# A change to a kernel

A Trainium2 kernel in raw Bass. Each change is traced through the code before it is run; then its result is given, and at the end why.

## The inputs

From the reference program:

~~~python
D_MODEL = 1024
BATCH = 1
SEQ = 256
DEPTH = 1
MEM_LEN = 256
EPS = 1e-6
M_HEADS = 4
M_DV = D_MODEL // 8
M_DQK = M_DV // 2
M_CONV = 4
M_CHUNK = 64
A_HEADS = 8
A_KV_HEADS = 2
A_DH = 64
WINDOW = 128
A_BLOCK = 128
X_HEADS = 4
X_DH = D_MODEL // X_HEADS
P_HEADS = 8
P_NKEYS = 128
P_EXPERTS = P_NKEYS * P_NKEYS
P_KEY_DIM = 128
P_TOPK = 16
P_TOKEN_BLOCK = 128
IN_SIZES = (M_HEADS * M_DQK, M_HEADS * M_DQK, M_HEADS * M_DV, M_HEADS * M_DV, M_HEADS, M_HEADS,
            A_HEADS * A_DH, A_KV_HEADS * A_DH, A_KV_HEADS * A_DH)
P_IN = sum(IN_SIZES)
MIX_WIDTH = M_HEADS * M_DV + A_HEADS * A_DH
DEPTH_2 = 2
SB_HEADS = 8
SB_HEAD_DIM = 64
SB_WIDTH = SB_HEADS * SB_HEAD_DIM
RET_HEADS = 4
RET_HEAD_DIM = 128
RET_WIDTH = RET_HEADS * RET_HEAD_DIM
EVEN_IN = 3 * SB_WIDTH + 4 * RET_WIDTH
GLA_HEADS = 4
GLA_DK = 128
GLA_DV = 256
GLA_K_WIDTH = GLA_HEADS * GLA_DK
GLA_V_WIDTH = GLA_HEADS * GLA_DV
GLA_GATE_RANK = 16
GLA_GATE_TAU = 16.0
D_FF = 2816
CONV_WIDTH = 3
def setup_inputs(seed=0):
    out = dict(first_inputs(seed))
    for name, value in second_inputs(seed + 1).items():
        if name != "x":
            out[name + "_2"] = value
    return out
def setup_inputs(seed=0):
    import zlib
    import numpy as np
    out = dict(_drawn_inputs(seed))
    spreads = {}
    factors = {'conv_b': 3.36,
     'b_igate': 64.0,
     'g_mhead': 4.32,
     'sinks': 2.995,
     'g_cross': 8.0,
     'g_mem': 8.0,
     'g_ffn': 31.894,
     'sb_q_gain_2': 8.0,
     'sb_k_gain_2': 8.0,
     'ret_out_gain_2': 4.913,
     'gla_b_alpha_2': 3.21,
     'gla_out_gain_2': 20.23,
     'ffn_conv_b_2': 8.0,
     'ffn_norm_g_2': 3.973}
    for name, (base, spread) in spreads.items():
        noise = np.random.default_rng([zlib.crc32(name.encode()), seed]).standard_normal(out[name].shape)
        drawn = base * np.exp(spread * noise) if base else spread * noise
        out[name] = __import__('jax').numpy.asarray(drawn.astype(out[name].dtype))
    for name, factor in factors.items():
        out[name] = (out[name] * factor).astype(out[name].dtype)
    return out
~~~

## The kernel

This version passes the check below. Parts that the changes do not touch are left out, as marked.

~~~python
from contextlib import ExitStack
import numpy as np
import concourse.bass as bass
from concourse import mybir
F32 = mybir.dt.float32
F32R = mybir.dt.float32r
U32 = mybir.dt.uint32
I32 = mybir.dt.int32
ALU = mybir.AluOpType
ACT = mybir.ActivationFunctionType
AX = mybir.AxisListType.X
P = 128
D = 1024
T = 256
TB = T // P
KD = D // P
EPS = 1e-6
RAW = 3
HIGH = 3
LOW = 2
SLOT = KD * 256
HALF = 64
NEG = -3.0e38
MASKED = -1.0e30
PAIRS = 64
UNITS = 2 * P
UNIT = KD * P
RAW_U = 4
# ... lines 29 to 34 stand in the diff
           ("even", 14), ("even_out", 4), ("up0", 22), ("down0", 11),
           ("odd", 13), ("odd_out", 4), ("up1", 22), ("down1", 11)]
SLOT_OF = {}
for _name, _n in WEIGHTS:
    SLOT_OF[_name] = sum(n for _, n in WEIGHTS[:[w for w, _ in WEIGHTS].index(_name)])
N_SLOTS = sum(n for _, n in WEIGHTS)
BEFORE = SLOT_OF["even"]
COLS = {}
_c = 0
for _name, _n in [("g_mix", 8), ("g_cross", 8), ("g_mem", 8), ("g_ffn", 8), ("mix0", 8), ("ffn0", 8),
                  ("mix1", 8), ("ffn1", 8), ("g_final", 8), ("conv_w", 16), ("conv_b", 4), ("b_i", 1), ("b_f", 1),
                  ("sb_q", 1), ("sb_k", 1), ("cw0", 66), ("cb0", 22), ("cw1", 66), ("cb1", 22)]:
    COLS[_name] = (_c, _n)
    _c += _n
N_COLS = _c
ROWS = {}
_c = 0
for _name, _n in [("g_mhead", 512), ("sinks", 8), ("ret", 128), ("gla", 256)]:
    ROWS[_name] = (_c, _n)
    _c += _n
N_ROWS = _c
CONST = {}
_c = 0
for _name, _n in [("ident", 128), ("iota", 128)]:
    CONST[_name] = (_c, _n)
    _c += _n
N_KEPT = _c
for _name, _n in [("causal", 128), ("strict", 128), ("negstrict", 128),
                  ("negones", 128), ("band", 256), ("sel", 512), ("cos", 128), ("sin", 128), ("decay", 1024),
                  ("tri64", 128), ("blk64", 128), ("half", 2)]:
    CONST[_name] = (_c, _n)
    _c += _n
N_CONST = _c
def residual_turns(stage, n, first, begun=0):
    return [(stage, 2 - begun), (f"norm{n}", 1), (stage, 1), (f"norm{n}", 1), (stage, 1), (f"norm{n}", 1), (first, 1), (f"norm{n}", 1)]
SPREAD_AT = (20, 41)
def groups_of(q):
    done = [min(max(8 * (p - SPREAD_AT[0] - 1) // 5, 0), T // GROUP) for p in (q - 1, q)]
    return list(range(*done))
STEPS = 30
FIRST_STEPS = 4
WEIGHT = [9] * 2 + [11] * 4 + [9] * 2 + [11] * 2 + [13] + [7] * 2 + [8] * 2 + [7] * 4 + [8] * 2 + [8] + [13] * 6 + [3, 8]
_steps = [(0, s) for s in range(FIRST_STEPS, STEPS - 1)]
for _k in range(1, 4):
    _steps += [(_k, s) for s in range(4)] + [(_k - 1, STEPS - 1)] + [(_k, s) for s in range(4, STEPS - 1)]
# ... lines 80 to 86 stand in the diff
        _done += WEIGHT[_s[1]]
ROUTE[81].append(_steps[-1])
GATE_AT = [next(q for q in range(PAIRS) if (k, STEPS - 2) in ROUTE[2 * q] + ROUTE[2 * q + 1]) for k in range(4)]
def peer_turns():
    out = []
    for q in range(PAIRS):
        out += [("sel", 1)] * (q in SPREAD_AT) + [("A", 1)] + [("keys", 4)] * (q == 0)
        out += [("G", len(groups_of(q)))] if groups_of(q) else []
    return out + [("peer", 4)]
TURNS = ([("norm0", 4), ("w_qk", 2), ("w_gk", 1), ("spread0", 1), ("w_aq", 2), ("w_av", 1), ("wscore", 6), ("w_v", 1), ("avT", 1), ("mcols", 1),
          ("mrow", 2), ("norm1", 4), ("w_v", 1), ("w_o", 1), ("mscore", 4), ("w_o", 1), ("spread1", 1), ("xk", 1), ("mout", 4),
          ("xk", 1), ("wT", 8), ("xk", 1), ("wout", 2), ("xk", 1), ("hmT", 2), ("xv", 1)]
         + [("res0", 2), ("norm2", 1), ("res0", 1), ("norm2", 1), ("res0", 1), ("norm2", 1), ("xv", 1), ("norm2", 1), ("xq", 1)]
         + [("xq", 3), ("xscore", 4), ("xv", 2), ("xT", 4), ("xout", 4)] + residual_turns("res1", 3, "pq")
         + [("pq", 1), ("spread3", 1), ("pq", 3), ("keys", 4), ("pq", 3)] + peer_turns()
         + [("norm4", 4), ("even", 6), ("sbT", 4), ("even", 1), ("sbz0", 4), ("even", 3), ("sbR0", 4), ("retT", 4), ("sbz1", 4),
            ("even", 1), ("rscore", 3), ("", 5), ("rscore", 1), ("even", 1), ("rout", 1), ("", 5), ("rout", 1), ("", 2),
            ("even", 1), ("sbR1", 4), ("", 1), ("even", 1), ("", 1), ("sbout", 1), ("rT", 2), ("sbout", 1)]
         + residual_turns("res2", 5, "up0")
         + [("up0", 1), ("spread5", 1), ("up0", 20), ("res3", 4), ("norm6", 2), ("odd", 1), ("norm6", 2), ("ga", 1), ("odd", 1), ("spread6", 1),
            ("gx", 2), ("odd", 2), ("cum", 4), ("dec", 1), ("odd", 2), ("glaT", 4)]
         + 4 * [("gscore", 2), ("gstate", 2), ("odd", 1), ("gout", 2)] + [("odd", 2), ("gT", 2), ("res4", 1), ("gT", 2)]
         + residual_turns("res4", 7, "up1", 1)
         + [("up1", 1), ("spread7", 1), ("up1", 20), ("res5", 4)])
EVEN = [0, 1, 3, 4, 5, 6, 2]
PIECES = [1, 1, 4, 4, 1, 4, 2, 4]
SPREADS = [0, 1, 3, 5, 6, 7]
BEHIND = [0, 2, 3, 4, 5, 6, 7]
TURN_OF = {}
_seen = {}
_uses = [0] * 8
_c = 0
for _name, _n in TURNS:
    for _i in range(_n):
        if _name:
            TURN_OF[_name, _seen.get(_name, 0)] = (_c % 8, _uses[_c % 8])
            _seen[_name] = _seen.get(_name, 0) + 1
            _uses[_c % 8] += 1
        _c += 1
QUARTERS = [slice(i * SLOT // 4, (i + 1) * SLOT // 4) for i in range(4)]
class Steps:
    def __init__(self, eng, own):
        self.eng, self.own, self.n = eng, own, {}
    def __call__(self, ins, sem=None):
        sem = sem or self.own
        self.n[sem.name] = self.n.get(sem.name, 0) + 1
        ins.then_inc(sem, 1)
        self.eng.wait_ge(sem, self.n[sem.name])
def program(nc, t):
    with ExitStack() as ctx:
        def sb(name, shape, dt=F32):
            return ctx.enter_context(nc.sbuf_tensor(name, shape, dt))
        sems = {}
        def sem(name):
            if name not in sems:
                sems[name] = ctx.enter_context(nc.semaphore(name))
            return sems[name]
        ps = [ctx.enter_context(nc.psum_tensor(f"bank{b}", [P, 512], F32)) for b in range(8)]
        bank_full = [sem(f"bank_full{b}") for b in range(8)]
        bank_drained = [sem(f"bank_drained{b}") for b in range(8)]
        class Area:
            def __init__(self, at):
                self.at = at
            def beside(self, at, by):
                self.at += (at + by - self.at) % 128
            def __call__(self, name, *shape, dt=F32):
                self.at = -(-self.at // 8) * 8
                ap = nc.alloc_sbuf_tensor_at(name, [P, *shape], dt, offset=FIRST_BYTE + 4 * self.at)
                self.at += int(np.prod(shape))
                assert self.at <= WORDS, (name, self.at)
                return ap
        keep = Area(0)
        h = keep("h", TB, D)
        CROSSING_AT = keep.at
        keep.at += 64
        XH = keep.at
        xh = keep("xh", KD, T, dt=F32R)
# ... lines 164 to 171 left out
        RAW_AT = keep.at
# ... lines 173 to 253 left out
        raw_u = Area(RAW_AT)("raw_u", RAW_U, UNIT)
        aside = Area(RAW_AT + RAW_U * UNIT)
# ... lines 256 to 264 left out
        hi_u = units("hi_u", HIGH_U, UNIT, dt=F32R)
        lo_u = units("lo_u", LOW_U, UNIT, dt=F32R)
# ... lines 267 to 274 left out
        lo_up = crossing("lo_up", UNIT, dt=F32R)
# ... lines 276 to 284 left out
        def low_unit(u):
            return lo_u[:, (u + 1) % LOW_U, :] if u <= P else lo_up[:, :] if u % 2 else lo_u[:, 0, :]
# ... lines 287 to 305 left out
        sbL = e4("sbL", 4, 384)
        sbR = sbA
        rs = sq4[:, :, :].rearrange("p b d -> p (b d)")[:, D:2 * D].rearrange("p (h b d) -> p h b d", h=4, b=2)
        rW = Area(XH)("rW", 4, 384)
        f5 = Area(ARENA2 + 128)
        gated_of = []
        for layer_, by in ((0, 0), (1, 0)):
            halves = Area(ARENA2)
            halves.beside(HIGH_AT, by)
            gated_of.append((halves(f"gh{layer_}", 22, T, dt=F32R), halves(f"gl{layer_}", 22, T, dt=F32R)))
        f5.at += 2 * 22 * T
        upad = f5("upad", 2, T + 2)
        fc = f5("fc", 2, T)
        fs = f5("fs", 2, T)
        gated = f5("gated", 2, T)
        o6 = Area(ARENA2)
        ov = [o6(f"ov{i}", TB, 512) for i in range(6)]
        gaT = o6("gaT", T)
        walpha = o6("walpha", 512)
        la = o6("la", TB, 512)
        lb = o6("lb", TB, 512)
        cumt = o6("cumt", TB, 512)
        sqx = Area(o6.at)("sqx", 8, T)
        eA = o6("eA", TB, 512)
        eB = o6("eB", TB, 512)
        qg = o6("qg", TB, 512)
        kg = o6("kg", TB, 512)
        kc = o6("kc", TB, 512)
        qgT = o6("qgT", 4, T)
        kgT = o6("kgT", 4, T)
        decT = small[:, 96:112]
        aP = o6("aP", 2, TB, P)
        state = o6("state", 2, 3, T)
        og = Area(ARENA2)("og", TB, D)
        normed = {0: (xh, xl), 1: (memh, meml), 2: (nh1, nl1), 3: (nh1, nl1), 4: halves_of[0], 5: halves_of[1], 6: halves_of[2], 7: halves_of[3]}
        gains = {0: "g_mix", 1: "g_mem", 2: "g_cross", 3: "g_ffn", 4: None, 5: "ffn0", 6: "mix1", 7: "ffn1"}
        def gain(n, k):
            return small[:, 312 + k:313 + k] if n == 4 else col(gains[n], k)
        block = ctx.enter_context(nc.Block())
        loaded = [sem(f"raw_loaded{s}") for s in range(RAW)]
        weights_used = sem("weights_used")
        params = sem("params_loaded")
        mem_loaded = sem("mem_loaded")
        S = sem
        def turn(stage, i):
            b, u = TURN_OF[stage, i]
            return ps[b], b, u
        @block.sync
        def _(sp):
            def weights(n):
                if RAW <= n < BEFORE or n >= BEFORE + RAW:
                    sp.wait_ge(S("weights_split"), n - RAW + 1)
                sp.dma_start(raw[:, n % RAW, :], t["weights"][n]).then_inc(loaded[n % RAW], 16)
            sp.dma_start(kept[:, 0:P], t["const"][:, 0:P]).then_inc(S("ident_loaded"), 16)
            for tb in range(TB):
                sp.dma_start(h[:, tb, :], t["x"][tb * P:(tb + 1) * P, :]).then_inc(S(f"x_loaded{tb}"), 16)
            for half in range(2):
                place = slice(half * SLOT // 2, (half + 1) * SLOT // 2)
                sp.dma_start(raw[:, 0, place], t["weights"][0][:, place]).then_inc(loaded[0] if half else S("first_loaded"), 16)
            weights(1)
            weights(2)
            sp.dma_start(kept[:, P:], t["const"][:, P:N_KEPT]).then_inc(S("iota_loaded"), 16)
            sp.dma_start(memx[:, :, :], t["mem"].rearrange("(b p) d -> p b d", p=P)).then_inc(mem_loaded, 16)
            weights(3)
            weights(4)
            sp.dma_start(const[:, :], t["const"][:, N_KEPT:]).then_inc(S("const_loaded"), 16)
            weights(5)
            sp.dma_start(rows[:, :], t["rows"][0:N_ROWS].partition_broadcast(P)).then_inc(S("rows_loaded"), 16)
            for n in range(6, BEFORE):
                weights(n)
            for u in range(UNITS):
                if u == UNITS - 4:
                    for i in range(2):
                        sp.wait_ge(S(f"aside{i}"), 16 * (PAIRS // 2))
                    sp.wait_ge(S("unit_used"), P + 2)
                    weights(BEFORE)
                if u < RAW_U:
# ... lines 383 to 388 stand in the diff
                    sp.wait_ge(S("unit_split"), UNITS - RAW_U + 2 * (n - BEFORE))
                weights(n)
            for half in range(2):
                for tb in range(TB):
                    b, u = TURN_OF["res5", 2 * half + tb]
                    sp.wait_ge(bank_drained[b], u + 1)
                    cols_ = slice(half * 512, (half + 1) * 512)
                    sp.dma_start(t["out"][tb * P:(tb + 1) * P, cols_], h[:, tb, cols_]).then_inc(S("stored"), 16)
            sp.wait_ge(S("stored"), 2 * 16 * TB)
        @block.gpsimd
        def _(pool):
# ... lines 400 to 405 stand in the diff
                    pool.wait_ge(bank_full[b], u + 1)
                for j in range(GROUP):
                    at = GROUP * g + j
                    pool.tensor_scalar(oh2[:, g % 2, j, :], cst("iota"), sel_T[:, 1, at:at + 1], None, ALU.is_equal)                        .then_inc(S("oh2_made"), 1)
            for g in range(T // GROUP):
                if g % (P // GROUP) == 0:
                    b, u = TURN_OF["sel", g // (P // GROUP)]
                    pool.wait_ge(bank_drained[b], u + 1)
                second_hots(g)
            b, u = TURN_OF["G", T // GROUP - 1]
            pool.wait_ge(bank_full[b], u + 1)
            for q in range(PAIRS):
                pool.wait_ge(S(f"aside{q % 2}"), 16 * (q // 2 + 1))
                if q >= 4:
                    pool.wait_ge(S("coef_made"), q - 3)
                pool.dma_start(a_in[:, q % 4, :], t["aside"][q]).then_inc(S(f"back{q % 4}"), 16)
                if q == 3:
                    b, u = TURN_OF["A", PAIRS - 1]
                    pool.wait_ge(bank_full[b], u + 1)
                    pool.dma_start(g_final[:, :], t["rows"][N_ROWS:].partition_broadcast(P)).then_inc(S("final_loaded"), 16)
            b, u = TURN_OF["peer", 3]
            pool.wait_ge(bank_full[b], u + 1)
            pool.dma_start(const[:, :], t["const"][:, N_KEPT:]).then_inc(S("const_back"), 16)
            pool.dma_start(rows[:, :], t["rows"][0:N_ROWS].partition_broadcast(P)).then_inc(S("rows_back"), 16)
            pool.wait_ge(S("odd_free"), 1)
            pool.dma_start(walpha[0:17, :], t["walpha"]).then_inc(S("walpha_loaded"), 16)
            pool.wait_ge(S("gla_means"), 1)
            for hd in (2, 3):
                for tb in range(TB):
                    x = og[:, tb, hd * T:(hd + 1) * T]
                    pool.tensor_tensor(x, x, row("gla"), ALU.mult).then_inc(S("gla_gained"), 1)
        @block.tensor
        def _(pe):
            cur = {}
            def open_(stage, i):
                bank, b, u = turn(stage, i)
                if u:
                    pe.wait_ge(bank_drained[b], u)
                cur["b"] = b
                return bank
            def close(ins):
                ins.then_inc(bank_full[cur["b"]], 1)
            def drained(stage, *which):
                for i in which:
                    _, b, u = turn(stage, i)
                    pe.wait_ge(bank_drained[b], u + 1)
            def slot(name, i, width=256, k=KD):
                n = SLOT_OF[name] + i
                pe.wait_ge(S("weights_split"), n + 1)
                return [w.rearrange("p (k n) -> p k n", k=k) for w in (whi[:, n % HIGH, :], wlo[:, n % LOW, :])]
            def freeing(ins):
                if cur.pop("free", False):
                    ins.then_inc(weights_used, 1)
                return ins
            def norm_T(n, src, i):
                bank = open_(f"norm{n}", i)
                for c in range(2):
                    for tb in range(TB):
                        a = (2 * i + c) * P
                        mm = pe.transpose(bank[:, c * T + tb * P:c * T + (tb + 1) * P], src[:, tb, a:a + P], ident)
                close(mm)
            def spread_roots(n):
                pe.wait_ge(S("diag_made"), 2 * (SPREADS.index(n) + 1))
                bank = open_(f"spread{n}", 0)
                for tb in range(TB):
                    mm = pe.matmul(bank[:, tb * P:(tb + 1) * P], ones[:, :], diag[:, tb, :], start=True, stop=True)
                close(mm)
            def three(out, lhs, rhs, first, last, skip=False):
                freeing(pe.matmul(out, lhs[0], rhs[0], start=first, stop=False, skip_group_check=skip))
                pe.matmul(out, lhs[0], rhs[1], start=False, stop=False, skip_group_check=skip)
                return pe.matmul(out, lhs[1], rhs[0], start=False, stop=last, skip_group_check=skip)
            def rows_of(n, i, bank, outs, w, src):
                drained(f"norm{n}", i)
                for out, lhs, rhs in outs:
                    for k in (2 * i, 2 * i + 1):
                        mm = three(out, lhs(w, src, k), rhs(w, src, k), k == 0 and out is outs[0][0], k == KD - 1, True)
                return mm
            def outs_T(bank):
# ... lines 484 to 681 left out
                    drained(stage, 3)
                    norm_T(n, h, 3)
                w = slot(*slot_of)
                bank = open_(first, 0)
                of = cur["b"]
                rows_of(n, 0, bank, outs(bank), w, normed[n])
                if not between:
                    drained(stage, 3)
                    norm_T(n, h, 3)
                for i in range(1, 4):
                    mm = rows_of(n, i, bank, outs(bank), w, normed[n])
                cur["b"] = of
                close(mm)
                free_slot()
            residual("res0", "out", 2, "xq", ("xq", 0), outs_T, between=lambda: chunk("xv", 1, "xv_b", 0, mem))
            for i in range(1, 4):
                chunk_T("xq", i, "xq", i, normed[2])
            drained("xk", 0, 1, 2, 3)
            for g in range(2):
                drained("xq", 2 * g, 2 * g + 1)
                for tb in range(TB):
                    bank = open_("xscore", 2 * g + tb)
                    for c in range(2):
                        hd = 2 * g + c
                        for dc in range(2):
                            mm = pe.matmul(bank[:, c * T:(c + 1) * T], xqT[:, 2 * hd + dc, tb * P:(tb + 1) * P],
                                           kxT[:, 2 * hd + dc, :], start=(dc == 0), stop=(dc == 1))
                    close(mm)
            for i in range(2):
                chunk("xv", 2 + i, "xv_c", i, mem)
            pe.wait_ge(S("cross_probs"), 2)
            for hd in range(4):
                bank = open_("xT", hd)
                for kb in range(2):
                    for tb in range(TB):
                        a = kb * T + tb * P
                        mm = pe.transpose(bank[:, a:a + P], xP[:, tb, hd, kb * P:(kb + 1) * P], ident)
                close(mm)
            for hd in range(4):
                drained("xv", hd)
                drained("xT", hd)
                bank = open_("xout", hd)
                for dc in range(2):
                    for kb in range(2):
                        a = hd * T + dc * P
                        mm = pe.matmul(bank[:, dc * T:(dc + 1) * T], vx[:, kb, a:a + P], xT[:, hd, kb, :],
                                       start=(kb == 0), stop=(kb == 1))
                close(mm)
            residual("res1", "xo", 3, "pq", ("pq", 0), outs_T, ready={2 * hd: [("xout", hd)] for hd in range(4)})
            def key_products(tb, part):
                pe.wait_ge(S("keys_loaded"), 16)
                drained("pq", *range(4 * part, 4 * part + 4))
                for g in (2 * part, 2 * part + 1):
                    bank = open_("keys", 4 * part + 2 * tb + g % 2)
                    for c in range(4):
                        lst = 4 * g + c
                        mm = pe.matmul(bank[:, c * P:(c + 1) * P], pqT[:, lst, tb * P:(tb + 1) * P],
                                       keysT[:, lst % 2, :], start=True, stop=True)
                    close(mm)
            for part in range(2):
                for i in range(max(1, 4 * part), 4 * part + 4):
                    chunk_T("pq", i, "pq", i, normed[3])
                    if i == 1:
                        spread_roots(3)
                    if i == 4:
                        for tb in range(TB):
                            key_products(tb, 0)
            def unit(u):
                pe.wait_ge(S("unit_split"), u + 1)
                return hi_u[:, u % HIGH_U, :], low_unit(u)
            def unit_done(ins, u):
                if 0 < u < UNITS - 1:
                    ins.then_inc(S("unit_used"), 1)
                else:
                    freeing(ins)
            def down_unit(u, out):
                w = unit(u)
# ... lines 759 to 764 stand in the diff
                        unit_done(mm, u)
                    pe.matmul(out, w[0][:, kp], xl[:, k, :], start=False, stop=False)
                    mm = pe.matmul(out, w[1][:, kp], xh[:, k, :], start=False, stop=(k == KD - 1))
                return mm
            def spread_group(g):
                pe.wait_ge(S("oh1_made"), g + 1)
                pe.wait_ge(S("oh2_made"), GROUP * (g + 1))
                bank = open_("G", g)
                for j in range(GROUP):
                    mm = pe.matmul(bank[:, j * P:(j + 1) * P], oh2[:, g % 2, j, :], oh1[:, g % 2, j, :], start=True, stop=True)
                close(mm)
            for q in range(PAIRS):
                if q in SPREAD_AT:
                    tb = SPREAD_AT.index(q)
                    pe.wait_ge(S("routed"), tb + 1)
                    bank = open_("sel", tb)
                    for i, src in enumerate((ef[:, tb, 0, :, :], ef[:, tb, 1, :, :], gate[:, tb, :])):
                        src = src if i == 2 else src.rearrange("p h k -> p (h k)")
                        mm = pe.transpose(bank[:, i * P:(i + 1) * P], src, ident)
                    close(mm)
                bank = open_("A", q)
                of = cur["b"]
                down_unit(2 * q, bank[:, 0:T])
                if q == 0:
                    for tb in range(TB):
                        key_products(tb, 1)
                for g in groups_of(q)[:1]:
                    spread_group(g)
                mm = down_unit(2 * q + 1, bank[:, T:2 * T])
                cur["b"] = of
                close(mm)
                for g in groups_of(q)[1:]:
                    spread_group(g)
            banks, of = [], []
            for i in range(4):
                banks.append(open_("peer", i))
                of.append(cur["b"])
            def up_half(c, w, half, tb):
                q, j = c // 2, c % 2
                tok = slice(tb * P, (tb + 1) * P)
                c_hi, c_lo = [x[:, j, tok] for x in pair_halves(q)]
                out, cs = banks[2 * half + tb][:, :], slice(half * 512, (half + 1) * 512)
                first = pe.matmul(out, c_hi, w[0][:, cs], start=(c == 0), stop=False)
                pe.matmul(out, c_hi, w[1][:, cs], start=False, stop=False)
                mm = pe.matmul(out, c_lo, w[0][:, cs], start=False, stop=(c == P - 1))
                if c == P - 1:
                    cur["b"] = of[2 * half + tb]
                    close(mm)
                return first
            for c in range(P - 2):
                if c % 2 == 0:
                    pe.wait_ge(S("coef_low"), c // 2 + 1)
                w = unit(P + c)
                for tb in range(TB):
                    for half in range(2):
                        mm = up_half(c, w, half, tb)
                        if tb + half == 0:
                            unit_done(mm, P + c)
            pe.wait_ge(S("coef_low"), P // 2)
            last = [unit(P + P - 2)]
            for half in range(2):
                for j in range(2):
                    if half == 0 and j == 1:
                        last.append(unit(P + P - 1))
                    for tb in range(TB):
                        if half + j + tb == 3:
                            drained("peer", 0, 1)
                            for i in range(2):
                                norm_T(4, h, i)
                        mm = up_half(P - 2 + j, last[j], half, tb)
                        if half + j + tb == 0:
                            unit_done(mm, P + P - 2)
            drained("peer", 2, 3)
            for i in range(2, 4):
                norm_T(4, h, i)
            w = slot("even", 0)
            bank = open_("even", 0)
# ... lines 842 to 1103 left out
        def _(act):
# ... lines 1105 to 1118 left out
            def squares(x, tb, piece, pieces):
                w = D // pieces
                place = slice(piece * w, (piece + 1) * w)
# ... lines 1122 to 1140 left out
            def rooted(n):
                act.wait_ge(S("rooted"), BEHIND.index(n) + 1)
# ... lines 1143 to 1148 left out
            def mix_hi(stage, i, c, tok):
                bank = full(stage, i)
                a(A(xmh[:, c:c + (2 if tok is None else 4), slice(0, T) if tok is None else slice(tok * P, (tok + 1) * P)],
# ... lines 1152 to 1163 left out
            for half in range(2):
                place = slice(half * SLOT // 2, (half + 1) * SLOT // 2)
# ... lines 1166 to 1322 left out
            def unit_hi(u):
                act.wait_ge(S(f"unit_loaded{u % RAW_U}"), 16 * (u // RAW_U + 1))
                if u >= HIGH_U:
                    act.wait_ge(S("unit_used"), u - HIGH_U + 1)
                a(A(hi_u[:, u % HIGH_U, :], raw_u[:, u % RAW_U, :], ACT.Copy), S("unit_high"))
# ... lines 1328 to 1351 left out
            def coef_high(q):
                act.wait_ge(S("coef_made"), q + 1)
                if q >= 3:
                    act.wait_ge(S("unit_used"), P + 2 * (q - 2) + 2)
                a(A(by_block(pair_halves(q)[0]), spread_g[:, :, 2 * q:2 * q + 2, :], ACT.Copy), S("coef_high"))
            for q in range(PAIRS):
# ... lines 1358 to 1362 left out
                if q in GATE_AT:
                    part = GATE_AT.index(q)
# ... lines 1365 to 1367 left out
                if q in SPREAD_AT:
                    tb = SPREAD_AT.index(q)
# ... lines 1370 to 1557 left out
        def _(dve):
# ... lines 1559 to 1597 left out
            def norm_lo(n, i):
                dve.wait_ge(S("norm_high"), 4 * n + i + 1)
                bank = full(f"norm{n}", i)
                for c in range(2):
                    k = 2 * i + c
                    ins = V.scalar_tensor_tensor(out=normed[n][1][:, k, :], in0=bank[:, c * T:(c + 1) * T], scalar=gain(n, k),
                                                 in1=normed[n][0][:, k, :].bitcast(F32), op0=ALU.mult, op1=ALU.subtract)
# ... lines 1605 to 1610 left out
            def split_lo(n, half=None):
# ... lines 1612 to 1615 left out
                place = slice(0, SLOT) if half is None else slice(half * SLOT // 2, (half + 1) * SLOT // 2)
                v(V.tensor_tensor(wlo[:, n % LOW, place], raw[:, n % RAW, place], whi[:, n % HIGH, place].bitcast(F32), ALU.subtract),
# ... lines 1618 to 1626 left out
            def mix_lo(stage, i, c, tok):
                dve.wait_ge(S("high_made"), order.index((stage, i)) + 1)
                at = (slice(c, c + (2 if tok is None else 4)), slice(0, T) if tok is None else slice(tok * P, (tok + 1) * P))
                drain(V.tensor_tensor(xml[:, at[0], at[1]], turn(stage, i)[0][:, :].rearrange("p (c t) -> p c t", c=2 if tok is None else 4),
                                      xmh[:, at[0], at[1]].bitcast(F32), ALU.subtract), stage, i)
# ... lines 1632 to 1661 left out
            for i, place in enumerate(QUARTERS):
# ... lines 1663 to 1666 left out
                v(V.tensor_tensor(wlo[:, 0, place], raw[:, 0, place], whi[:, 0, place].bitcast(F32), ALU.subtract),
# ... lines 1668 to 1670 left out
            for half in range(2):
                place = slice(half * SLOT // 2, (half + 1) * SLOT // 2)
# ... lines 1673 to 1676 left out
                v(V.tensor_tensor(wlo[:, 1, place], raw[:, 1, place], whi[:, 1, place].bitcast(F32), ALU.subtract),
# ... lines 1678 to 1708 left out
            v(V.tensor_tensor(gates[0:4, 3, :], gates[0:4, 3, :], gates[0:4, 2, :], ALU.subtract))
            v(V.tensor_tensor_scan(gates[0:4, 4, :], gates[0:4, 0, :], gates[0:4, 3, :], 0.0, ALU.mult, ALU.add))
            v(V.tensor_tensor(gates[0:4, 5, :], gates[0:4, 1, :], gates[0:4, 4, :], ALU.subtract))
# ... lines 1712 to 1739 left out
            v(V.tensor_tensor(s, row("sinks").unsqueeze(1).to_broadcast([P, 2, 8]), m, ALU.subtract))
# ... lines 1741 to 1839 left out
            def normed_x_low(j):
                dve.wait_ge(S("xn_high"), j + 1)
                v(V.tensor_tensor(xl[:, 2 * j:2 * j + 2, :], tmp[:, j % 2, :].rearrange("p (c t) -> p c t", c=2),
                                  xh[:, 2 * j:2 * j + 2, :].bitcast(F32), ALU.subtract), S("xn_split"))
# ... lines 1844 to 1865 left out
            def pick(tb, part, s_, which):
                hs = slice(4 * part, 4 * part + 4)
                if which == 2:
                    v(V.tensor_reduce(ef[:, tb, s_, hs, :], onehot[:, hs, :, :], AX, ALU.add))
                    return
                if which == 0:
                    v(V.tensor_tensor(onehot[:, hs, :, :], posf[:, s_, hs, :].unsqueeze(3).to_broadcast([P, 4, 16, 16]),
                                      io.unsqueeze(1).unsqueeze(1).to_broadcast([P, 4, 16, 16]), ALU.is_equal))
                else:
                    of = i16f[:, 8 * part:8 * part + 8, :].rearrange("p (h s) k -> p h s k", s=2)[:, :, s_, :]
                    v(V.tensor_tensor(onehot[:, hs, :, :], onehot[:, hs, :, :], of.unsqueeze(2).to_broadcast([P, 4, 16, 16]), ALU.mult))
            def route(k, step):
                tb, part = k // 2, k % 2
                hs = slice(4 * part, 4 * part + 4)
                gt = gate[:, tb, HALF * part:HALF * (part + 1)].rearrange("p (h k) -> p h k", h=4)
                if step == 0:
                    drained("keys", 4 * part + 2 * tb, 4 * part + 2 * tb + 1)
                if step < 2:
                    best8(0, tb, part, 0, step)
                elif step < 4:
                    places(0, tb, part, 0, step - 2)
                elif step < 6:
                    strike(0, tb, part, step - 4)
                elif step < 8:
                    best8(0, tb, part, 1, step - 6)
                elif step < 10:
                    places(0, tb, part, 1, step - 8)
                elif step == 10:
                    of = v16[:, 8 * part:8 * part + 8, :].rearrange("p (h s) k -> p h s k", s=2)
                    v(V.tensor_tensor(cand[:, hs, :].rearrange("p h (a b) -> p h a b", a=16),
                                      of[:, :, 0, :].unsqueeze(3).to_broadcast([P, 4, 16, 16]),
                                      of[:, :, 1, :].unsqueeze(2).to_broadcast([P, 4, 16, 16]), ALU.add))
                elif step < 13:
                    best8(1, tb, part, 0, step - 11)
                elif step < 15:
                    places(1, tb, part, 0, step - 13)
                elif step < 17:
                    strike(1, tb, part, step - 15)
                elif step < 19:
                    best8(1, tb, part, 1, step - 17)
                elif step < 21:
                    places(1, tb, part, 1, step - 19)
                elif step == 21:
                    lists_ = slice(8 * part, 8 * part + 8)
                    v(V.tensor_copy(i16f[:, lists_, :], i16[:, lists_, :]))
                    v(V.tensor_scalar(posab[:, 0, hs, :], pos[:, hs, :], 4, None, ALU.logical_shift_right))
                    v(V.tensor_scalar(posab[:, 1, hs, :], pos[:, hs, :], 15, None, ALU.bitwise_and))
                    v(V.tensor_copy(posf[:, :, hs, :], posab[:, :, hs, :]))
                elif step < 28:
                    pick(tb, part, (step - 22) // 3, (step - 22) % 3)
                elif step == 28:
                    v(V.tensor_tensor(gt, top[:, hs, :], top[:, hs, 0:1].to_broadcast([P, 4, 16]), ALU.subtract), S("gate_diff"))
                elif step == 29:
                    dve.wait_ge(S("gate_exp"), k + 1)
                    gs = small[:, 304:308]
                    v(V.tensor_reduce(gs, gt, AX, ALU.add))
                    v(V.reciprocal(gs, gs))
                    v(V.tensor_tensor(gt, gt, gs.unsqueeze(2).to_broadcast([P, 4, 16]), ALU.mult),
                      S("routed") if part == 1 else None)
            before = {7: FIRST_STEPS}
            done = 0
            for i in range(8):
                if i:
                    point(SLOT_OF["pq"] + i)
                else:
                    inv_root(3)
                if i == 3:
                    take_spread(3, spread)
                    normed_x(0)
                    normed_x(1)
                elif i == 4:
                    normed_x_low(0)
                    normed_x(2)
                    normed_x_low(1)
                elif i == 5:
                    normed_x(3)
                    normed_x_low(2)
                    normed_x_low(3)
                for step in range(done, before.get(i, done)):
                    route(0, step)
                done = before.get(i, done)
            def unit_lo(u):
# ... lines 1948 to 1954 stand in the diff
                    drained("sel", g // (P // GROUP))
                if g >= 2:
                    full("G", g - 2)
                for j in range(GROUP):
                    at = GROUP * g + j
                    last = V.tensor_scalar(oh1[:, g % 2, j, :], cst("iota"), sel_T[:, 0, at:at + 1], sel_T[:, 2, at:at + 1],
                                           ALU.is_equal, ALU.mult)
                v(last, S("oh1_made"))
            def coef(q):
                dve.wait_ge(S(f"back{q % 4}"), 16 * (q // 4 + 1))
                x = spread_g[:, :, 2 * q:2 * q + 2, :]
                v(V.tensor_tensor(x, x, a_in[:, q % 4, :].rearrange("p (c b t) -> p b c t", c=2, b=TB), ALU.mult), S("coef_made"))
            def coef_low(q):
                dve.wait_ge(S("coef_high"), q + 1)
                hi, lo = pair_halves(q)
                v(V.tensor_tensor(by_block(lo), spread_g[:, :, 2 * q:2 * q + 2, :], by_block(hi).bitcast(F32), ALU.subtract),
                  S("coef_low"))
            dve.wait_ge(weights_used, BEFORE - 2)
            unit_lo(0)
            full("pq", 7)
            for q in range(PAIRS):
                for step in ROUTE[2 * q]:
                    route(*step)
                unit_lo(2 * q + 1)
                for g in groups_of(q)[1:]:
                    first_hots(g)
                if q == PAIRS - 1:
                    drained("G", *range(T // GROUP - 8, T // GROUP))
                    coef(0)
                    coef(1)
                for step in ROUTE[2 * q + 1]:
                    route(*step)
                unit_lo(2 * q + 2)
                if q + 1 < PAIRS:
                    for g in groups_of(q + 1)[:1]:
                        first_hots(g)
            coef_low(0)
            for q in range(PAIRS):
                unit_lo(P + 2 * q + 1)
                if q + 2 < PAIRS:
                    coef(q + 2)
                if q + 1 < PAIRS:
                    coef_low(q + 1)
                    unit_lo(P + 2 * q + 2)
            for half in range(2):
                split_lo(BEFORE, half)
                for tb in range(TB):
                    bank = full("peer", 2 * half + tb)
                    piece = h[:, tb, half * 512:(half + 1) * 512]
                    ins = V.tensor_tensor(piece, bank[:, :], piece, ALU.add)
                    drain(ins, "peer", 2 * half + tb)
            signal("peer_added")
            for i in range(4):
                norm_lo(4, i)
            split_lo(BEFORE + 1)
            dve.wait_ge(S("final_squares"), 2)
            v(V.tensor_scalar(small[:, 16:18], small[:, 14:16], 1.0 / D, EPS, ALU.mult, ALU.add), S("final_means"))
            split_lo(BEFORE + 2)
            dve.wait_ge(S("final_roots"), 1)
            v(V.reciprocal(small[:, 20:22], small[:, 18:20]))
            dve.wait_ge(S("final_loaded"), 16)
            for tb in range(TB):
                v(V.scalar_tensor_tensor(out=h[:, tb, :], in0=h[:, tb, :], scalar=small[:, 20 + tb:21 + tb], in1=g_final[:, :],
                                         op0=ALU.mult, op1=ALU.mult), S("block1_done"))
            split_lo(BEFORE + 3)
            inv_root(4)
            v(V.memset(ones[:, :], 1.0))
            def halves(q, tb):
                x = ev[q][:, tb, :].rearrange("p (h d) -> p h d", h=8)
                y = sq4[:, tb, q * 512:(q + 1) * 512].rearrange("p (h d) -> p h d", h=8)
                return x, y, 256 + 16 * tb + 8 * q
            dve.wait_ge(S("const_back"), 16)
            dve.wait_ge(S("rows_back"), 16)
            def rotary(q, half):
                drained("even", 4 + 2 * q + half)
                cs = [cst(n_).rearrange("p (b d) -> p b d", b=TB).unsqueeze(2).to_broadcast([P, TB, 2, HALF]) for n_ in ("cos", "sin")]
                x = ev[3 + q][:, :, half * T:(half + 1) * T].rearrange("p b (h s d) -> p b h s d", h=2, s=2)
                part = xs[:, 0:256].rearrange("p (b h d) -> p b h d", b=TB, h=2)
# ... lines 2033 to 2035 left out
                v(V.tensor_tensor(y[:, :, :, 0, :], y[:, :, :, 0, :], part, ALU.subtract))
# ... lines 2037 to 2039 left out
            def stick_logs(grp):
                zs = [turn(f"sbz{grp}", c)[0] for c in range(4)]
                dve.wait_ge(S("sb_log"), grp + 1)
                for c in range(4):
                    v(V.scalar_tensor_tensor(out=sbL[:, c, :], in0=zs[c][:, 0:384], scalar=0.0, in1=sbA[:, c, :],
                                             op0=ALU.max, op1=ALU.add))
                    drain(V.scalar_tensor_tensor(out=sbB[:, c, :], in0=zs[c][:, 0:384], scalar=0.0, in1=sbA[:, c, :],
                                                 op0=ALU.min, op1=ALU.subtract), f"sbz{grp}", c)
# ... lines 2048 to 2108 left out
            for hd in range(4):
                for tb in range(TB):
                    at = 288 + 2 * hd + tb
                    place = slice((hd % 2) * T + tb * P, (hd % 2) * T + (tb + 1) * P)
# ... lines 2113 to 2127 left out
            def ffn(layer):
# ... lines 2129 to 2132 left out
                def low(m):
                    dve.wait_ge(S("gated_high"), 22 * layer + m + 1)
                    high, rest = gated_of[layer]
                    v(V.tensor_tensor(rest[:, m, :], gated[:, m % 2, :], high[:, m, :].bitcast(F32), ALU.subtract), S("ffn_gated"))
# ... lines 2137 to 2195 left out
            v(V.tensor_tensor(la[:, :, :], lb[:, :, :], la[:, :, :], ALU.subtract), S("log_alpha"))
            odd(4)
            drained("odd", 0, 1, 2)
            for tb in range(TB):
                drained("cum", 2 * tb)
                bank = full("cum", 2 * tb + 1)
                drain(V.tensor_tensor(cumt[:, tb, :], bank[:, :], lb[:, tb, :], ALU.subtract), "cum", 2 * tb + 1)
# ... lines 2203 to 2298 left out
def pack(inp):
# ... lines 2300 to 2346 left out
    down_units = g["expert_down"][0].reshape(P, P, KD, P).transpose(0, 3, 2, 1).reshape(P, P, UNIT)
    experts = np.concatenate([down_units, g["expert_up"][0].reshape(P, P, UNIT)], 0)
# ... lines 2349 to 2370 left out
~~~

## The check

Each version is built for the chip and then run in the instruction-level simulator with its race detector on. The run must end, and the outputs must be finite and agree with the reference within bounds. A version can fail by a data race, a semaphore race, a deadlock, NaN or inf, wrong values, a read of memory that it has not written, or a refusal by the build. The simulator fills memory that was never written with NaN and refuses most reads of bytes that still belong to an earlier tile.

## Change 1, to the kernel above

~~~diff
--- before.py
+++ after.py
@@ -29,6 +29,8 @@
 HIGH_U = 3
 LOW_U = 2
 GROUP = 4
+SHARED = range(2, 39)
+OWN_COLS = 5 * P
 FIRST_BYTE = 16512
 WORDS = 53200
 WEIGHTS = [("in", 10), ("xk", 4), ("xv_a", 1), ("out", 4), ("xv_b", 1), ("xq", 4), ("xv_c", 2), ("xo", 4), ("pq", 8),
@@ -80,7 +82,7 @@
 _steps.append((3, STEPS - 1))
 ROUTE = [[] for _ in range(2 * PAIRS)]
 _first = _steps.index((1, STEPS - 1)) + 1
-for _part, _at, _shares in ((_steps[:_first], 0, 39), (_steps[_first:-1], 39, 41)):
+for _part, _at, _shares in ((_steps[:_first], 0, 33), (_steps[_first:-1], 33, 47)):
     _sum, _done = sum(WEIGHT[s] for _, s in _part), 0
     for _s in _part:
         ROUTE[_at + (2 * _done + WEIGHT[_s[1]]) * _shares // (2 * _sum)].append(_s)
@@ -383,6 +385,8 @@
                     sp.wait_ge(S("weights_split"), BEFORE - 2 + u // 2 + 1)
                 else:
                     sp.wait_ge(S("unit_split"), u - RAW_U + 1)
+                    if u - RAW_U in SHARED:
+                        sp.wait_ge(S("unit_rest"), SHARED.index(u - RAW_U) + 1)
                 sp.dma_start(raw_u[:, u % RAW_U, :], t["experts"][u]).then_inc(S(f"unit_loaded{u % RAW_U}"), 16)
             for n in range(BEFORE + 1, N_SLOTS):
                 if n < BEFORE + RAW:
@@ -400,6 +404,11 @@
             pool.wait_ge(S("iota_loaded"), 16)
             pool.wait_ge(S("cross_done"), 1)
             pool.dma_start(keysT[:, :, :], t["keysT"]).then_inc(S("keys_loaded"), 16)
+            for u in SHARED:
+                pool.wait_ge(S("unit_high"), u + 1)
+                pool.wait_ge(S("unit_used"), u - LOW_U + 1)
+                pool.tensor_tensor(low_unit(u)[:, OWN_COLS:], raw_u[:, u % RAW_U, OWN_COLS:], hi_u[:, u % HIGH_U, OWN_COLS:].bitcast(F32),
+                                   ALU.subtract).then_inc(S("unit_rest"), 1)
             def second_hots(g):
                 if g >= 2:
                     b, u = TURN_OF["G", g - 2]
@@ -759,6 +768,8 @@
                 for k in range(KD):
                     if u == 0 and k % 2 == 0:
                         pe.wait_ge(S("xn_split"), k // 2 + 1)
+                    if u in SHARED and k * P == OWN_COLS:
+                        pe.wait_ge(S("unit_rest"), SHARED.index(u) + 1)
                     kp = slice(k * P, (k + 1) * P)
                     mm = pe.matmul(out, w[0][:, kp], xh[:, k, :], start=(k == 0), stop=False)
                     if k == 0:
@@ -1948,7 +1959,8 @@
                 dve.wait_ge(S("unit_high"), u + 1)
                 if u >= LOW_U:
                     dve.wait_ge(S("unit_used"), u - LOW_U + 1)
-                v(V.tensor_tensor(low_unit(u), raw_u[:, u % RAW_U, :], hi_u[:, u % HIGH_U, :].bitcast(F32), ALU.subtract),
+                own = slice(0, OWN_COLS if u in SHARED else UNIT)
+                v(V.tensor_tensor(low_unit(u)[:, own], raw_u[:, u % RAW_U, own], hi_u[:, u % HIGH_U, own].bitcast(F32), ALU.subtract),
                   S("unit_split"))
             def first_hots(g):
                 if g % (P // GROUP) == 0:
~~~

### Trace

1. The hunks, in order.
   - Constants: `SHARED = range(2, 39)` and `OWN_COLS = 5 * P` = 640 are new.
   - `ROUTE`: the first part of the routing steps goes to 33 shares at 0, the second to 47 shares at 33 (before: 39 at 0, 41 at 39). `GATE_AT` follows it.
   - sync: before a `raw_u` slot is reloaded there is one more wait, on the new semaphore `unit_rest`.
   - gpsimd: 37 subtractions write `low_unit(u)[:, 640:]` from `raw_u` and `hi_u`, each incrementing `unit_rest`.
   - tensor: `down_unit` waits on `unit_rest` at k = 5.
   - vector: `unit_lo` writes only columns 0:640 for shared units.

2. Meaning of `unit_used`. `unit_done(mm, u)` sits under `if k == 0`, so unit u signals with its first matmul, for u from 1 on. The value v therefore says that unit v has begun. The Trainium skill's TensorE page says MATMULs start and complete in program order, so all of units 0..v-1 are finished.

3. Low buffer, first trip. For u = 2, Pool waits `unit_high >= 3` and `unit_used >= 1`. `low_unit(2)` is `lo_u[:, 1, :]`, last filled by unit 0 (slot (0+1)%2 = 1). `unit_used >= 1` means unit 1 has begun, so unit 0's reads of slot 1 are over, and DVE's whole-width write came before them through `unit_split`. Pool's write of 640:1024 is ordered after both. DVE's own write for unit 2 covers 0:640, which is disjoint.

4. Middle trip, u = 20: slot 1, wait `unit_used >= 19`, so unit 18, the slot's earlier owner, is finished. PE reads `w[1]` for k = 0..4 (columns 0..639) after `unit_split >= 21`. At k = 5, `k * P == OWN_COLS` holds (640), and PE waits `unit_rest >= 19`. `SHARED.index(20)` is 18, and the 19th increment is unit 20's. k = 6 and 7 follow on the same queue.

5. Last trip, u = 38, and what follows. Pool waits `unit_used >= 37`. Unit 39 is written whole by DVE over slot 0, where Pool wrote unit 37's tail. DVE waits `unit_used >= 38`, so unit 37 is finished on PE, and that includes PE's wait for unit 37's `unit_rest`. Unit 40 over unit 38's slot waits `unit_used >= 39`, the same chain. Both write-after-write pairs are ordered through PE.

6. Can `raw_u` be overwritten while Pool reads it? SP loads unit u into the slot of unit u-4. For u = 6, `u - RAW_U` = 2 is in `SHARED`, so SP waits `unit_split >= 3` and `unit_rest >= 1`. For u = 42 it waits `unit_rest >= 37`, the final count. For u = 43 the old unit 39 is not shared. Pool's own read follows the DMA because `unit_high >= u+1` comes from ACT, which waited on `unit_loaded` before its copy.

7. Can `hi_u` be overwritten under Pool? `unit_hi(u+3)` waits `unit_used >= u+1`. That increment is on PE's first matmul of unit u+1, which lies after PE's `unit_rest` wait inside unit u. Pool's read is complete by then.

8. Semaphore and Pool overlap. `unit_rest` has a single incrementing engine and is never cleared. The GPSIMD page warns that one Q7 core may start the next Pool instruction early. Unit u+1 uses the other low slot and nothing that unit u wrote, and reuse at u+2 needs `unit_used >= u+1`, hence `unit_rest` for u. An instruction's completion joins all eight cores, so a count stands for landed data.

9. Legality. Both inputs and the output are SBUF, so Pool touches no PSUM. The call form matches the existing `pool.tensor_tensor(x, x, row("gla"), ALU.mult)`. Offset 640 x 4 bytes is element-aligned. The output dtype F32R and the bitcast input repeat DVE's operand types. The skill does not say that Pool refuses F32R; a small risk stays. `low_unit`, `raw_u` and `hi_u` are defined before the block. The DVE/Pool port lock only delays one of them.

10. Does the Pool queue now block something needed earlier? The loop stands after the `keysT` DMA, so `keys_loaded` is not delayed. After it comes `second_hots(0)`, which waits for `sel` 0, opened at q = 20 (unit 40). Pool's last trip needs only unit 37 begun. PE's unit u reaches k = 5 with `unit_used` = u already signalled, and Pool asked only for u-1, so no cycle forms. The first G group is at q = 22.

11. Routing placement. The weights sum to 286 for a part of the routing; steps 4..28 sum to 238, steps 0..3 to 40, step 29 to 8. The first part sums to 572, the second to 524.
    - (0,28): 473*33//1144 = 13, q = 6. (0,29): 564*33//1144 = 16, q = 8.
    - (1,28): 1045*33//1144 = 30, q = 15. (1,29): 1136*33//1144 = 32, q = 16.
    - (2,28): 33 + 473*47//1048 = 54, q = 27. (2,29): 33 + 25 = 58, q = 29.
    - (3,28): 33 + 46 = 79, q = 39. (3,29): 81, q = 40.
    
    All indices fit, order is kept, and `GATE_AT` = [6, 15, 27, 39] is distinct.

12. Could the gate exponentials deadlock? The tightest gap is k = 1: ACT computes it at q = 15, and DVE waits `gate_exp >= 2` in `ROUTE[32]`, before `unit_lo(33)`. ACT's code around the gate is left out. A bound comes from the earlier schedule: there (1,28) fell at 1045*39//1144 = 35, q = 17, and (3,28) at 79, q = 39, both in the odd half. A gate at q is thus reached with ACT having already made what `unit_lo(2q+1)` needs, and likely needing no low unit past 2q+1. Translated to q = 15, ACT likely needs at most unit 31's low half, and DVE has issued 31 and 32 before `ROUTE[32]`. The odd placement at 13 has the same shape as 35. No cycle is formed, provided the ACT loop body is uniform in q.

13. Is the `keys` wait moved too early? (1,0) falls at 485*33//1144 = 13, in q = 6 after `unit_lo(13)`, and waits for keys 4 and 5. They are produced at q = 0, just after A(0)'s turn; their banks come round again at A(5) and A(6). PE's A(6), unit 12, must itself wait for that drain, so the drain cannot hang on any unit past 11. The DVE wait is satisfiable.

14. `sel` deadlines. `routed` 1 comes in `ROUTE[32]` (q = 16), before q = 20. `routed` 2 comes in `ROUTE[81]` (q = 40), before q = 41. The routing's arithmetic and order do not change, and the tail subtraction is the same arithmetic on another engine, so values should stay.

15. Weighing. No fault was found. The riskiest new access is Pool's read of `raw_u[:, u % RAW_U, OWN_COLS:]` against SP's reload, closed by `sp.wait_ge(S("unit_rest"), SHARED.index(u - RAW_U) + 1)`. What remains is the unseen ACT loop and Pool's F32R output. The forecast is that the version passes.

Verdict before the run: it passes the check (chance of passing: 91 in 100).

### Result

The version passed the check. It also gave the right result on a Trainium2 chip.

## Why change 1 passed

A near version failed with a data race:

~~~text
RaceCondition: Single-core race (core 0)
WRITE(lo_u_113) without proper synchronization with prior op READ(whi_58) which is PE instruction #2009, but this WRITE is only synchronized with PE instructions through #1987.
Prior Instruction I-3899 :  PE Matmult out=[dt.float32@bank6_set:[[512, 128], [1, 256]]] in=[dt.float32r@nl1_104_set+1792:[[2048, 128], [1, 256]], dt.float32r@whi_58_set+3840:[[6144, 128], [1, 128]]] start_tensor_calc=False stop_tensor_calc=False tile_size=(128, 128) tile_position=(0, 0) 
[cut]
~~~

From that version to this one:

~~~diff
--- before.py
+++ after.py
@@ -30,5 +30,5 @@
 LOW_U = 2
 GROUP = 4
-SHARED = range(1, 39)
+SHARED = range(2, 39)
 OWN_COLS = 5 * P
 FIRST_BYTE = 16512
@@ -407,6 +407,5 @@
             for u in SHARED:
                 pool.wait_ge(S("unit_high"), u + 1)
-                if u >= LOW_U:
-                    pool.wait_ge(S("unit_used"), u - LOW_U + 1)
+                pool.wait_ge(S("unit_used"), u - LOW_U + 1)
                 pool.tensor_tensor(low_unit(u)[:, OWN_COLS:], raw_u[:, u % RAW_U, OWN_COLS:], hi_u[:, u % HIGH_U, OWN_COLS:].bitcast(F32),
                                    ALU.subtract).then_inc(S("unit_rest"), 1)
~~~

Pool now writes `low_unit(u)[:, OWN_COLS:]`. The easiest break is its first write, because the bytes of `lo_u` still hold `whi` while the `pq` products read it. The message shows that overlap; the placement lines are left out.

In this version the first Pool unit is 2, after `pool.wait_ge(S("unit_used"), u - LOW_U + 1)`, a wait for 1. Only unit 1's first matmul gives that count. PE reaches it after all `pq` matmuls, and the Trainium skill's TensorE page says MATMULs start and complete in program order.

The near version began with `SHARED = range(1, 39)` and skipped that wait for unit 1 (`if u >= LOW_U:`). Pool then had only `unit_high`, from ACT. The message reports the write to `lo_u_113` against PE #2009 reading `whi_58`, synchronized only through #1987. The operands `nl1` at +1792 and `whi` at +3840 fit the hi-by-low product for k = 7 from whi slot 1, where `pq` 7 lands (37 % 3), so that chunk is likely.

Unit 1 is now DVE's alone, and `full("pq", 7)` stands between `unit_lo(0)` and DVE's `unit_lo(1)`. The ordering rule comes from the code and that page; the overlap comes from the message.

The trace in hindsight. The forecast was right. Steps 2 and 3 decided it: the wait for `unit_used` 1 holds Pool's first write behind PE. Step 3 used it only for unit 0's reads of the slot and missed the `whi` bytes below `lo_u`.

Step 12, "The tightest gap is k = 1", is false when counted in shares: k = 3 ties, 79 to 81 against 30 to 32, both two.

Step 15 named the `raw_u` reload as riskiest; the near failure was at the first `lo_u` write instead. Step 12 rested on the left-out ACT loop, and step 13 on the left-out drain of the keys. The pass settles both for this version, and the F32R doubt of step 9. The counts of steps 4 to 7, 11 and 14 recompute as stated.

To carry over. When part of a buffer's writes moves to another engine, check that the new engine has a wait that covers every earlier tenant of those bytes, on the first trips above all, where a guard such as `if u >= LOW_U` skips the loop's wait and the old engine was covered by a line outside the loop.
